# A change to a kernel

A Trainium2 kernel in Tile. Each change is traced through the code before it is run; then its result is given, and at the end why.

## The inputs

From the reference program:

~~~python
D_MODEL = 1024
BATCH = 1
SEQ = 256
DEPTH = 1
CHUNK = 64
CONV_K = 4
GDN_HEADS = D_MODEL // 128
GDN_DK = 128
GDN_DV = 128
GDN_QK = GDN_HEADS * GDN_DK
GDN_V = GDN_HEADS * GDN_DV
GDN_CONV_CH = 2 * GDN_QK + GDN_V
SSD_P = 64
SSD_HEADS = D_MODEL // SSD_P
SSD_G = 2
SSD_N = 128
SSD_INNER = SSD_HEADS * SSD_P
SSD_BC = SSD_G * SSD_N
SSD_CONV_CH = SSD_INNER + 2 * SSD_BC
MIX_WIDTH = GDN_V + SSD_INNER
IN_WIDTH = GDN_CONV_CH + GDN_V + 2 * GDN_HEADS + SSD_INNER + SSD_CONV_CH + SSD_HEADS
N_EXPERTS = 32
TOP_K = 4
D_FF = D_MODEL
SWIGLU_ALPHA = 1.702
SWIGLU_LIMIT = 7.0
EXPERT_BLOCK = 128
EPS = 1e-6
kernel_name = "hybrid_gdn_ssd_moe_adaln_block"
_first_inputs = setup_inputs
_narrow_inputs = setup_inputs
~~~

The reference program's inputs, by name, type and shape:

~~~text
x: float32 [1, 256, 1024]
c: float32 [1, 1024]
ada_w: float32 [1, 1024, 6144]
ada_b: float32 [1, 6144]
norm1_g: float32 [1, 1024]
norm2_g: float32 [1, 1024]
w_in: float32 [1, 1024, 6688]
gdn_conv_w: float32 [1, 4, 3072]
gdn_a_log: float32 [1, 8]
gdn_dt_bias: float32 [1, 8]
gdn_norm_g: float32 [1, 128]
ssd_conv_w: float32 [1, 4, 1536]
ssd_conv_b: float32 [1, 1536]
ssd_a_log: float32 [1, 16]
ssd_dt_bias: float32 [1, 16]
ssd_d: float32 [1, 16]
ssd_norm_g: float32 [1, 1024]
w_out: float32 [1, 2048, 1024]
router_w: float32 [1, 1024, 32]
router_b: float32 [1, 32]
moe_w_gu: float32 [1, 32, 1024, 2048]
moe_b_gu: float32 [1, 32, 2048]
moe_w_down: float32 [1, 32, 1024, 1024]
moe_b_down: float32 [1, 32, 1024]
final_g: float32 [1024]
~~~

## The kernel

This version passes the check below. Parts that the changes do not touch are left out, as marked.

~~~python
from contextlib import ExitStack, nullcontext
import concourse.bass as bass
import concourse.tile as tile
from concourse import mybir
from concourse._compat import with_exitstack
import concourse._compat as _compat
def _warn_once_fixed(msg, *args, **kwargs):
    pass
_compat.warn_once_per_call_stack = _warn_once_fixed
_compat.log.warn_once_per_call_stack = _warn_once_fixed
try:
    import concourse.bass as _b
    _b.log.warn_once_per_call_stack = _warn_once_fixed
except Exception:
    pass
FT = mybir.dt.float32
I32 = mybir.dt.int32
BF = mybir.dt.bfloat16
FR = mybir.dt.float32r
AF = mybir.ActivationFunctionType
OP = mybir.AluOpType
PSUM = bass.MemoryType.PSUM
AX = mybir.AxisListType
D = 1024
KT = D // 128
SEQ = 256
NH = 8
NS = 16
NE = 32
EPS = 1e-6
CAP = 64
XCAP = 32
XMAX = (SEQ - CAP) // XCAP
RING = 5
SLOTS = ("g", "odd", "c", "w", "s1", "yh", "yl", "even", "xd", "s2", "s3", "w", "w", "w", "w", "hh", "hl", "wh", "wl",
         "xT")
@with_exitstack
def trunk_kernel(ctx: ExitStack, tc: tile.TileContext, x, c, ada_w, ada_b, norm1_g, norm2_g, w_in,
# ... lines 39 to 42 left out
    V, S, T, G = nc.vector, nc.scalar, nc.tensor, nc.gpsimd
    dbg = dbg or {}
    def dump(name, ap):
        if name in dbg:
            nc.gpsimd.dma_start(dbg[name], ap)
    const = ctx.enter_context(tc.tile_pool(name="const", bufs=1))
    ring = ctx.enter_context(tc.tile_pool(name="ring", bufs=1, reuse_waits="tile"))
    front = ExitStack()
    gd = front.enter_context(tc.tile_pool(name="gdn", bufs=1))
    fr = front.enter_context(tc.tile_pool(name="front", bufs=1))
    fc = front.enter_context(tc.tile_pool(name="frontc", bufs=1))
    ps = front.enter_context(tc.tile_pool(name="psum", bufs=1, space=PSUM))
    ps2 = front.enter_context(tc.tile_pool(name="psum2", bufs=1, space=PSUM))
    def slot(tag, name, dt=FT, size=2048):
        return ring.tile([128, size], dt, name=name, tag=tag, bufs=RING if tag == "w" else 1)
    def load(src, shape, tag="w", after=None, chain=False):
        w = slot(tag, "w")
        n = 1
        for s in shape:
            n *= s
        v = w[:, :n]
        if len(shape) == 2:
            v = v.rearrange("p (a b) -> p a b", a=shape[0])
        with tc.issue_after(after.ins) if after else nullcontext():
            ins = nc.sync.dma_start(v, src)
        return (v, ins) if chain else v
    def pmm():
        return ps2.tile([128, 512], FT, name="mm", tag="mm", bufs=2)
    def pg():
        return ps.tile([128, 512], FT, name="g", tag="g", bufs=4)
    def piv():
        return ps2.tile([128, 2, 512], FT, name="iv", tag="iv", bufs=1)
    def ts(t):
        return slice(t * 128, t * 128 + 128)
    crows = fc.tile([8, 128], FT)
    nc.sync.dma_start(crows, c.rearrange("o (a p) -> (o a) p", p=128))
    ROW = {}
    def load_rows(tile_, col0, queue, what):
        r = 0
        for name, ap, n in what:
            queue.dma_start(tile_[r:r + n], ap.rearrange("o (a p) -> (o a) p", p=128))
            ROW[name] = col0 + r
            r += n
    rows = fc.tile([56, 128], FT)
    load_rows(rows, 0, nc.sync, (("n1", norm1_g, 8), ("ab", ada_b, 48)))
    xt = const.tile([128, 2, D], FT)
# ... lines 89 to 94 left out
    def part(tag, off, shape):
        if tag not in parts:
            parts[tag] = slot(tag, "t_" + tag)
        n = 1
        for d in shape:
            n *= d
        v = parts[tag][:, off:off + n]
        names = "abcd"[:len(shape)]
        return v if len(shape) == 1 else v.rearrange("p (" + " ".join(names) + ") -> p " + " ".join(names),
                                                     **{k: d for k, d in zip(names[1:], shape[1:])})
    BC = part("s3", 0, [4, SEQ])
    whs, wls = slot("wh", "whs", FR), slot("wl", "wls", FR)
    nth = {}
    def turn(name):
        nth[name] = 1 - nth.get(name, 1)
        return nth[name]
    taken = [0]
    def tmp(n, dt=FT):
        taken[0] += n
        v = scratch[:, taken[0] - n:taken[0]]
        return v if dt is FT else v.bitcast(dt)
# ... lines 116 to 121 left out
    rows2 = const.tile([48, 128], FT)
    load_rows(rows2, 64, nc.gpsimd, (("n2", norm2_g, 8), ("scb", ssd_conv_b, 12), ("sng", ssd_norm_g, 8),
                                     ("gng", gdn_norm_g, 1), ("fg", final_g.rearrange("(o d) -> o d", o=1), 8)))
    wbd = fc.tile([128, KT, 32], FT)
    nc.gpsimd.dma_start(wbd[:, :, 0:16], w_in[:, :, 4096:4112].rearrange("o (k p) n -> p (o k) n", p=128))
    nc.gpsimd.dma_start(wbd[:, :, 16:32], w_in[:, :, 6672:6688].rearrange("o (k p) n -> p (o k) n", p=128))
    prow = fc.tile([1, 96], FT)
    r0 = 0
    PR = {}
# ... lines 131 to 139 left out
    rw = fc.tile([128, KT, NE], FT)
    nc.gpsimd.dma_start(rw, router_w.rearrange("o (k p) e -> p (o k) e", p=128))
    ident = const.tile([128, 128], FT)
    V.tensor_scalar(ident, ji, 0.0, None, op0=OP.is_equal)
    incl = fc.tile([128, 128], FT)
    V.tensor_scalar(incl, ji, 0.0, None, op0=OP.is_ge)
    after = fc.tile([128, 128], FT)
    V.tensor_scalar(after, ji, 0.0, None, op0=OP.is_lt)
    before = fc.tile([128, 128], FT)
    V.tensor_scalar(before, ji, 0.0, None, op0=OP.is_gt)
    ones = fc.tile([128, 128], FT)
    V.memset(ones, 1.0)
    half = fc.tile([128, 2, 128], FT)
# ... lines 153 to 155 left out
    colc = fc.tile([128, 4], FT)
# ... lines 157 to 160 left out
    quarter = fc.tile([128, 128], FT)
# ... lines 162 to 165 left out
    V.tensor_scalar(s64, pcol_i, 63, None, op0=OP.bitwise_and)
    x64 = tmp(64, I32)
    V.tensor_tensor(x64, l64, s64, op=OP.bitwise_xor)
    l64f = const.tile([128, 64], FT)
# ... lines 170 to 174 left out
    incl64 = fc.tile([128, 64], FT)
    V.tensor_tensor(incl64, l64f, s64f, op=OP.is_ge)
    id64 = fc.tile([128, 64], FT)
    V.tensor_tensor(id64, l64f, s64f, op=OP.is_equal)
    lt64 = tmp(64)
    V.tensor_tensor(lt64, l64f, s64f, op=OP.is_lt)
    after_b = fc.tile([128, 128], FT)
# ... lines 182 to 186 left out
    for b in (1, 2, 4, 8, 16, 32):
        V.tensor_scalar(lvl, x64f, float(b), None, op0=OP.is_ge)
        m = fc.tile([128, 64], FT, name=f"mls{b}")
        V.scalar_tensor_tensor(m, x64f, float(2 * b), lvl, op0=OP.is_lt, op1=OP.mult)
        mls[b] = m
        if b == 1:
            m1sl = fc.tile([128, 64], FT)
            V.tensor_tensor(m1sl, m, incl64, op=OP.mult)
        V.tensor_tensor(m, m, lt64, op=OP.mult)
    def rsqrt(v, shape, pool, name):
        y = pool.tile(shape, FT, name=name + "y")
        t = pool.tile(shape, FT, name=name + "t")
        yi = y.bitcast(I32)
        V.tensor_scalar(yi, v.bitcast(I32), 1, None, op0=OP.logical_shift_right)
        V.tensor_scalar(yi, yi, -1.0, float(0x5F3759DF), op0=OP.mult, op1=OP.add)
        for it in range(3):
            V.tensor_tensor(t, y, y, op=OP.mult)
            V.scalar_tensor_tensor(t, t, -0.5, v, op0=OP.mult, op1=OP.mult)
            V.scalar_tensor_tensor(y, t, 1.5, y, op0=OP.add, op1=OP.mult)
        return y
    cact = fc.tile([128, KT], FT)
    cth = fc.tile([128, KT], FT)
# ... lines 209 to 212 left out
    V.tensor_scalar(cact, cact, 0.5, None, op0=OP.mult)
    cols = fc.tile([128, 128], FT)
    def to_cols(r, n, c0):
        p = pg()
        T.transpose(p[:, :n], r[:n], ident[:n, :n])
        V.tensor_copy(cols[:, c0:c0 + n], p[:, :n])
    to_cols(rows, 56, 0)
    def col(name, n):
        return cols[:, ROW[name]:ROW[name] + n]
    def row_bcast(p, r, n, start):
        src, r = (rows2[:37], r - 64) if r >= 64 else (rows[:56], r)
        m = src.shape[0]
        for i in range(n):
            T.matmul(p[:, ts(i)], ident[:m, r + i:r + i + 1].to_broadcast([m, 128]), src,
                     start=start, stop=start or i == n - 1)
    A1 = fc.tile([128, KT], FT)
    sh1 = fc.tile([128, KT], FT)
    A2 = const.tile([128, KT], FT)
    sh2 = const.tile([128, KT], FT)
    g1b = fc.tile([128, D], FT)
    g2p = {cap: const.tile([128, D * cap // 128], FT, name=f"g2p{cap}") for cap in (CAP, XCAP)}
    units, issued, done, oacc = [], [0], [0], []
    class Job:
        def __init__(self, unit, i):
            self.unit, self.i = unit, i
        def split(self):
# ... lines 239 to 246 left out
            for r in (slice(0, q), slice(q, 2 * q)):
                self.last = G.tensor_tensor(wl[:, r], w[:, r], wh[:, r], op=OP.subtract)
            if i:
                u.w = None
                issue(u.n + 1 + RING)
        def mm(self, part):
            self.unit.mm(self, part)
        def post(self):
            self.unit.post(self)
    class Win:
        def __init__(self, c0, *use):
            self.c0, self.use = c0, use
            self.jobs = [Job(self, i) for i in range(2)]
        def load(self):
            self.w = load(win_src[:, :, self.c0:self.c0 + 256], [KT, 256])
        def half(self, i):
            return self.w[:, :, ts(i)]
        def shaped(self, v):
            return v.rearrange("p (k m) -> p k m", k=KT)
        def mm(self, job, part):
            wh, wl = self.shaped(job.wh), self.shaped(job.wl)
            if part == 0:
                job.p = pmm()[:, :SEQ]
            for k in range(part * KT // 2, (part + 1) * KT // 2):
                for j, (a, b) in enumerate(((wh, 0), (wh, 1), (wl, 0))):
                    T.matmul(job.p, a[:, k], hs[b][:, k], start=(k == 0 and j == 0), stop=(k == KT - 1 and j == 2))
        def post(self, job):
            self.use[job.i](job.p)
    class Ada:
        def __init__(self, c0, finish):
            self.c0, self.finish = c0, finish
            self.jobs = []
        def load(self):
            self.w = load(ada_src[:, :, self.c0:self.c0 + 256], [KT, 256])
# ... lines 281 to 297 left out
    def ada_cols(u, dst):
        p = pg()
        for i in range(2):
            T.matmul(p[:, i:i + 1], u.a[:, ts(i)], u.over[:, 0:1], start=True, stop=True)
        V.tensor_tensor(dst, p[:, 0:2], col("ab", 48)[:, u.c0 // 128:u.c0 // 128 + 2], op=OP.add)
    def ada_rows(u, dst):
        p = pg()
        T.matmul(p[:, :256], u.over, u.a, start=True, stop=False)
        row_bcast(p, ROW["ab"] + u.c0 // 128, 2, False)
        for d, r in dst:
            S.activation(d, p[r, :256], AF.Copy)
    class Wout:
        def __init__(self, nn, kp):
            self.nn, self.kp = nn, kp
            self.jobs = [Job(self, i) for i in range(2)]
        def load(self):
            self.w = load(wout_src[:, 4 * self.kp:4 * self.kp + 4, self.nn * 512:self.nn * 512 + 512], [4, 512])
        def half(self, i):
            return self.w[:, 2 * i:2 * i + 2]
        def shaped(self, v):
            return v.rearrange("p (k m) -> p k m", k=2)
# ... lines 319 to 333 left out
        def post(self, job):
            if self.kp == 3 and job.i == 1:
                residual(self.nn)
    def issue(n):
        while issued[0] < min(n, len(units)):
            units[issued[0]].load()
            issued[0] += 1
# ... lines 341 to 367 left out
    def finish_ada(kind, c0, dst):
        u = Ada(c0, None)
        u.finish = lambda: kind(u, dst)
        return u
    pieces = []
# ... lines 373 to 377 left out
    for j in range(4):
        dst = []
        for cap in (CAP, XCAP):
            i, c0 = divmod(256 * j, D * cap // 128)
            r = slice(i * cap, i * cap + cap)
            dst.append((g2p[cap][r, c0:c0 + 256], r))
        pieces.append(finish_ada(ada_rows, 5 * D + 256 * j, dst))
    def conv(p, wc, bias, dst):
        acc = part("c", 1024 + turn("cacc") * SEQ, [SEQ])
        S.activation(acc, p, AF.Identity, bias=(0.0 if bias is None else bias), scale=wc(3))
        for s in (1, 2, 3):
            V.scalar_tensor_tensor(acc[:, s:], p[:, :SEQ - s], wc(3 - s), acc[:, s:], op0=OP.mult, op1=OP.add)
        th = part("c", 512 + turn("cth") * SEQ, [SEQ])
        S.activation(th, acc, AF.Tanh)
        if len(dst.shape) == 3:
            th, acc = (v.rearrange("p (c l) -> p c l", l=64) for v in (th, acc))
        V.scalar_tensor_tensor(dst, th, 1.0, acc, op0=OP.add, op1=OP.mult)
    def gate2(p, dst):
        th = part("c", 512 + turn("cth") * SEQ, [SEQ])
        S.activation(th, p, AF.Tanh, scale=0.5)
        if len(dst.shape) == 3:
            th, p = (v.rearrange("p (c l) -> p c l", l=64) for v in (th, p))
        V.scalar_tensor_tensor(dst, th, 1.0, p, op0=OP.add, op1=OP.mult)
    held = {}
    def hold(key, make):
        if key not in held:
            held[key] = make()
        return held[key]
    def pair_tile(pr, name):
        return part(("even", "odd")[pr % 2], ("kT", "qT", "vT", "zp").index(name) * 512, [4, 2, 64])
    def gdn_win(pr, kind):
        base = {"kT": 1024, "qT": 0, "vT": 2048, "zp": 3072}[kind]
        def use(hp):
            ct = (base + 256 * pr) // 128 + hp
            def f(p):
                dst = pair_tile(pr, kind)[:, :, hp]
                if kind == "zp":
                    gate2(p, dst)
                else:
                    conv(p, lambda j: cwg[:, j * 24 + ct:j * 24 + ct + 1], None, dst)
            return f
        return Win(base + 256 * pr, use(0), use(1))
    def ssd_win(c0, dst):
        def use(i):
            ct = (c0 - 5136) // 128 + i
            return lambda p: conv(p, lambda j: cws[:, j * 12 + ct:j * 12 + ct + 1], cbs[:, ct:ct + 1], dst(i))
        return Win(c0, use(0), use(1))
    def gate_tile(qd):
        return part("even", (3, 2, 0, 1)[qd] * 512, [2, SEQ])
    def ssd_gate(qd):
        def use(i):
            return lambda p: gate2(p, gate_tile(qd)[:, i])
        return Win(4112 + 256 * qd, use(0), use(1))
    def xT_(i):
        return hold("xT", lambda: slot("xT", "xT").rearrange("p (i m) -> p i m", i=8))[:, i]
    pairs = [[gdn_win(pr, kind) for kind in ("kT", "qT", "vT", "zp")] for pr in range(4)]
    xbc = [ssd_win(6160 + 256 * b, lambda i, b=b: BC[:, 2 * b + i]) for b in range(2)]
    xbc += [ssd_win(5136 + 256 * b, lambda i, b=b: xT_(2 * b + i)) for b in range(4)]
    order = pairs[0] + pairs[1] + xbc[0:2] + pairs[2] + xbc[2:4] + pairs[3] + xbc[4:6]
    order += [ssd_gate(qd) for qd in range(4)]
# ... lines 438 to 449 left out
    ss1 = fc.tile([128, 2], FT)
# ... lines 451 to 458 left out
    for k2 in range(KT // 2):
# ... lines 460 to 470 left out
        for i in range(2):
# ... lines 472 to 474 left out
            S.activation(hs[0][:, k], hT[:, k], AF.Copy)
            V.tensor_tensor(hs[1][:, k], hT[:, k], hs[0][:, k], op=OP.subtract)
    dump("hT", hT)
    to_cols(rows2, 37, 64)
    cwg = fc.tile([128, 96], FT)
# ... lines 480 to 482 left out
    cws = fc.tile([128, 48], FT)
# ... lines 484 to 486 left out
    cbs = fc.tile([128, 12], FT)
    V.tensor_scalar(cbs, col("scb", 12), 0.5, None, op0=OP.mult)
    gng = fc.tile([128, 1], FT)
    V.tensor_scalar(gng, col("gng", 1), 0.5, None, op0=OP.mult)
    sng = fc.tile([128, 8], FT)
    V.tensor_scalar(sng, col("sng", 8), 0.5, None, op0=OP.mult)
    pb = fc.tile([128, 96], FT)
# ... lines 494 to 496 left out
    def halves(dst, src):
        sv = src.rearrange("p (i h) -> p i h", h=2)
        V.tensor_copy(dst[0:64], sv[0:64, :, 0])
        V.tensor_copy(dst[64:128], sv[64:128, :, 1])
    alh = fc.tile([128, 4], FT)
    halves(alh, pb[:, PR["al"]])
    dbh = fc.tile([128, 4], FT)
    halves(dbh, pb[:, PR["db"]])
    dcol = fc.tile([128, 8], FT)
    halves(dcol, pb[:, PR["sd"]])
    nal = fc.tile([128, 4], FT)
    S.activation(nal, alh, AF.Exp)
    V.tensor_scalar(nal, nal, -1.0, None, op0=OP.mult)
    nals = fc.tile([128, 16], FT)
# ... lines 511 to 513 left out
    S.activation(wbh[:, 0], wbd, AF.Copy)
    V.tensor_tensor(wbh[:, 1], wbd, wbh[:, 0], op=OP.subtract)
    p = pg()
    for k in range(KT):
        for j, (a, b) in enumerate(((0, 0), (0, 1), (1, 0))):
            T.matmul(p[0:32, :SEQ], wbh[:, a, k], hs[b][:, k], start=(k == 0 and j == 0), stop=(k == KT - 1 and j == 2))
    bd = fr.tile([32, 4, 2, 64], FT, name="bd", tag="otmp", bufs=2)
# ... lines 521 to 525 left out
    sp = fc.tile([128, 48], FT)
    beta = fc.tile([128, 4, 4], FT)
# ... lines 528 to 538 left out
    V.tensor_scalar(beta, beta, 1.0, None, op0=OP.add)
    V.reciprocal(beta, beta)
    ab_ = fc.tile([128, 48], FT)
    V.scalar_tensor_tensor(ab_, sp, -1.0, sp, op0=OP.mult, op1=OP.max)
    ee = fc.tile([128, 48], FT)
    S.activation(ee, ab_, AF.Exp, scale=-1.0)
    s1 = fc.tile([128, 48], FT)
    V.tensor_scalar(s1, ee, 2.0, None, op0=OP.add)
    V.reciprocal(s1, s1)
    V.tensor_tensor(s1, s1, ee, op=OP.mult)
    s2 = fc.tile([128, 48], FT)
    V.tensor_tensor(s2, s1, s1, op=OP.mult)
    pl = fc.tile([128, 48], FT)
# ... lines 552 to 554 left out
    V.scalar_tensor_tensor(pl, pl, 2.0, s1, op0=OP.add, op1=OP.mult)
    V.scalar_tensor_tensor(sp, sp, 0.0, pl, op0=OP.max, op1=OP.add)
    gg = fc.tile([128, 4, 4], FT)
# ... lines 558 to 560 left out
    sa = fc.tile([128, 2, 16], FT)
# ... lines 562 to 566 left out
    kd = fc.tile([128, 4, 4], FT)
    cd = fc.tile([128, 2, 4, 4], FT)
    dec0 = fc.tile([128, 16], FT)
# ... lines 570 to 585 left out
    def bc64(m):
        return m[:, None, :].to_broadcast([128, 4, 64])
    def c4(v):
        return v.rearrange("p (c l) -> p c l", c=4)
    def gdn_pair(pr):
# ... lines 591 to 604 left out
        DT = part("g", 512, [4, 64])
        S.activation(DT, c4(pd[:, :256]), AF.Exp)
        V.tensor_tensor(DT, DT, bc64(incl64), op=OP.mult)
        kk = gd.tile([128, 4], FT, name="kk", bufs=2)
        V.tensor_scalar(kk, pd[:, 256:260], EPS, None, op0=OP.add)
        rk = rsqrt(kk, [128, 4], gd, "rk")
        rinv = gd.tile([128, 4], FT, name="rinv", bufs=2)
        V.tensor_tensor(rinv, kk, rk, op=OP.mult)
        aa = gd.tile([128, 4], FT, name="aa", bufs=2)
        V.tensor_tensor(aa, rk, rk, op=OP.mult)
# ... lines 615 to 617 left out
        def scores(p, r):
            for ch in range(4):
                for hp in range(2):
                    T.matmul(p[hp * 64:hp * 64 + 64, ch * 64:ch * 64 + 64], kT[:, ch, hp], r[:, ch, hp],
                             start=True, stop=True)
# ... lines 623 to 625 left out
        N = part("s3", 1024, [4, 64])
        V.tensor_tensor(N, c4(p[:, 0:256]), aD, op=OP.mult)
        N1 = part("g", 1024, [4, 64])
        V.tensor_tensor(N1, N, bc64(m1sl), op=OP.mult)
        Q = Qb[pr % 2]
        eg = gd.tile([128, 4, 2, 64], FT, name="eg")
# ... lines 632 to 662 left out
        def each(f):
            for i in range(2):
                for bank, hp in ((0, 0), (1, 1), (0, 1), (1, 0)):
                    f(bank, 2 * bank + i, slice(hp * 64, hp * 64 + 64), i)
        XZ = part("s2", 0, [2, 2, 2, 64])
        p = piv()
        each(lambda bk, ch, s, i: T.matmul(p[s, bk, i * 64:i * 64 + 64], N1[s, ch], id64[s],
                                           start=True, stop=True))
        idb = id64[:, None, None, :].to_broadcast([128, 2, 2, 64])
        V.tensor_tensor(XZ[:, :, 1], idb, N1.rearrange("p (b i) l -> p b i l", b=2), op=OP.subtract)
        V.tensor_tensor(XZ[:, :, 0], idb, p[:, :, 0:128].rearrange("p b (i l) -> p b i l", i=2), op=OP.subtract)
        next(extra)
        yield
        for b in (2, 4, 8, 16, 32):
            Y = part("g", 1024, [4, 64])
            p = piv()
            each(lambda bk, ch, s, i: T.matmul(p[s, bk, i * 64:i * 64 + 64], N[s, ch], XZ[s, bk, 0, i],
                                               start=True, stop=True))
            V.tensor_tensor(Y.rearrange("p (b i) l -> p b i l", b=2),
# ... lines 682 to 686 left out
            if b < 32:
                each(lambda bk, ch, s, i: T.matmul(p[s, bk, i * 64:i * 64 + 64], XZ[s, bk, 1, i], Y[s, ch],
                                                   start=True, stop=True))
            each(lambda bk, ch, s, i: T.matmul(p[s, bk, 128 + i * 64:128 + i * 64 + 64], Y[s, ch],
                                               XZ[s, bk, 1, i], start=True, stop=True))
            if b < 32:
                xv = XZ.rearrange("p b x i l -> p b (x i l)")
                V.tensor_tensor(xv, xv, p[:, :, 0:256], op=OP.subtract)
            else:
                for hp in range(2):
                    s = slice(hp * 64, hp * 64 + 64)
                    V.tensor_tensor(Zb[s].rearrange("p (b i) l -> p b i l", b=2)[:, :, :, hp * 64:hp * 64 + 64],
                                    XZ[s, :, 1], p[s, :, 128:256].rearrange("p b (i l) -> p b i l", i=2),
                                    op=OP.subtract)
            yield
        pO = pg()
        St = None
        for ch in range(4):
            if ch:
# ... lines 706 to 708 left out
                R = part("g", 1664 + ch % 2 * 128, [128])
                V.tensor_tensor(R, Vr[:, ch], p[:, :128], op=OP.subtract)
                yield
            else:
                R = Vr[:, 0]
# ... lines 714 to 738 left out
        osq = gd.tile([128, 4, 128], FT, name="osq", tag="eg")
# ... lines 740 to 747 left out
        vv = gd.tile([128, 4], FT, name="vv", bufs=2)
# ... lines 749 to 759 left out
        V.tensor_tensor(yf, yf, p, op=OP.mult)
        for hp in range(2):
            S.activation(c4(ygs[0][:, 2 * pr + hp]), y[:, :, hp], AF.Copy)
            V.tensor_tensor(c4(ygs[1][:, 2 * pr + hp]), y[:, :, hp], c4(ygs[0][:, 2 * pr + hp]), op=OP.subtract)
        yield
    def run(gen, upto, steps):
        left = 2 * (upto - done[0])
        owed = 0.0
        for _ in gen:
            owed += left / steps
            while owed >= 1:
                next(filler, None)
                owed -= 1
        while done[0] < upto:
            next(filler)
        next(filler, None)
# ... lines 776 to 780 left out
    def ssd():
# ... lines 782 to 785 left out
        CB = part("s1", 0, [4, 128])
# ... lines 787 to 804 left out
        for g in range(2):
            hs_ = slice(8 * g, 8 * g + 8)
            xe = gd.tile([128, 8, 64], FT, name="xe", tag="eg")
# ... lines 808 to 813 left out
        for qd in range(4):
# ... lines 815 to 857 left out
            if qd % 2:
                sn = gd.tile([128, 4], FT, name="sn")
                V.tensor_copy(sn, pn[:, 8 * g:8 * g + 4])
                V.tensor_tensor(sn, sn, pn[:, 8 * g + 4:8 * g + 8], op=OP.add)
                s4 = gd.tile([128, 2], FT, name="s4")
# ... lines 863 to 869 left out
                for ct in range(4 * g, 4 * g + 4):
                    V.scalar_tensor_tensor(xT[:, ct], xT[:, ct], sng[:, ct:ct + 1], p[:, 0:256],
                                           op0=OP.mult, op1=OP.mult)
                    S.activation(yss[0][:, ct], xT[:, ct], AF.Copy)
                    V.tensor_tensor(yss[1][:, ct], xT[:, ct], yss[0][:, ct], op=OP.subtract)
                yield
    ygs = [slot(tag, "ygs", FR).rearrange("p (k m) -> p k m", k=8) for tag in ("yh", "yl")]
    bias3 = const.tile([96, 3 * D], BF)
# ... lines 878 to 880 left out
    for j in range(3):
        bp = fr.tile([96, D], BF, name=f"bias{j}", tag="otmp", bufs=2)
        V.tensor_copy(bp, bf)
        if j < 2:
            V.tensor_tensor(bf, bf, bp, op=OP.subtract)
        for i in range(3):
            nc.scalar.dma_start(bias3[32 * j:32 * j + 32, i * D:i * D + D], bp[32 * i:32 * i + 32])
# ... lines 888 to 891 left out
    rwA = fc.tile([128, KT, NE], FT)
# ... lines 893 to 896 left out
    crow = fc.tile([128, NE], FT)
# ... lines 898 to 900 left out
    id3 = const.tile([96, NE], BF)
    for j in range(3):
        V.tensor_copy(id3[32 * j:32 * j + 32], ident[0:NE, 0:NE])
    slots = {}
    for cap in (CAP, XCAP):
        slots[cap] = const.tile([128, 128], FT, name=f"slots{cap}")
        for i in range(128 // cap):
            V.tensor_copy(slots[cap][:, i * cap:i * cap + cap], l64f[:, :cap])
    odd = const.tile([128, 2], FT, name="odd")
# ... lines 910 to 912 left out
    ss2 = fc.tile([128, 2, 2], FT)
    late = {}
    def residual(n):
# ... lines 916 to 920 left out
        for t in range(2):
            o = fr.tile([128, 512], FT, name="otmp", tag="otmp", bufs=2)
            V.tensor_tensor(o, oacc[n][t], g1b[:, ns], op=OP.mult)
            V.tensor_tensor(xt[:, t, ns], xt[:, t, ns], o, op=OP.add)
            S.activation(o, xt[:, t, ns], AF.Square, accum_out=ss2[:, t, n:n + 1])
            p = pg()
            for i in range(4):
                T.transpose(p[:, ts(i)], xt[:, t, n * 512 + i * 128:n * 512 + (i + 1) * 128], ident)
            S.activation(x1T[:, 4 * n:4 * n + 4, ts(t)], c4(p), AF.Copy)
            for k in range(4 * n, 4 * n + 4):
                T.matmul(plg[:, n * 64 + t * 32:n * 64 + t * 32 + 32], x1T[:, k, ts(t)], rwA[:, k],
                         start=(k == 4 * n), stop=(k == 4 * n + 3))
    run(ssd(), 60, 22)
    for _ in filler:
        pass
    plg = late["plg"]
    dump("x1", xt)
    s2s = fc.tile([128, 2], FT)
    V.tensor_reduce(s2s, ss2, op=OP.add, axis=AX.X)
    V.tensor_scalar(s2s, s2s, 1.0 / D, EPS, op0=OP.mult, op1=OP.add)
    rs2 = rsqrt(s2s, [128, 2], const, "n2s")
    def rt(name, n=NE, pool=fc):
        return pool.tile([128, 2, n], FT, name=name)
    lg = rt("lg")
    for t in range(2):
        V.scalar_tensor_tensor(lg[:, t], plg[:, t * 32:t * 32 + 32], rs2[:, t:t + 1], crow, op0=OP.mult, op1=OP.add)
        V.scalar_tensor_tensor(lg[:, t], plg[:, 64 + t * 32:96 + t * 32], rs2[:, t:t + 1], lg[:, t],
                               op0=OP.mult, op1=OP.add)
    m8 = fc.tile([128, 2, 8], FT)
    for t in range(2):
        V.max(m8[:, t], lg[:, t])
    thr = m8[:, :, 3:4].to_broadcast([128, 2, NE])
    gt = rt("gt", pool=const)
    V.tensor_tensor(gt, lg, m8[:, :, 0:1].to_broadcast([128, 2, NE]), op=OP.subtract)
    S.activation(gt, gt, AF.Exp)
    sel = rt("sel")
    V.tensor_tensor(sel, lg, thr, op=OP.is_gt)
    ngt = fc.tile([128, 2], FT)
    V.tensor_reduce(ngt, sel, op=OP.add, axis=AX.X)
    eqs = rt("eqs")
    V.tensor_tensor(eqs, lg, thr, op=OP.is_equal)
    eq = rt("eq")
    V.tensor_copy(eq, eqs)
    V.tensor_tensor(eq[:, :, 0:1], eq[:, :, 0:1], ngt[:, :, None], op=OP.add)
    cum = rt("cum")
    for t in range(2):
        V.tensor_tensor_scan(cum[:, t], ones[:, :NE], eq[:, t], 0.0, op0=OP.mult, op1=OP.add)
    V.scalar_tensor_tensor(eqs, cum, 4.0, eqs, op0=OP.is_le, op1=OP.mult)
    V.tensor_tensor(sel, sel, eqs, op=OP.add)
    p = pg()
    T.matmul(p[:, 0:32], before, sel[:, 0], start=True, stop=True)
    T.matmul(p[:, 32:64], before, sel[:, 1], start=True, stop=False)
    T.matmul(p[:, 32:64], ones, sel[:, 0], start=False, stop=True)
    for t in range(2):
        T.matmul(p[0:32, 64:96], ones[:, 0:32], sel[:, t], start=(t == 0), stop=(t == 1))
    pos = rt("pos", pool=const)
    V.scalar_tensor_tensor(pos, p[:, :64].rearrange("p (t e) -> p t e", t=2), 1.0, sel, op0=OP.add, op1=OP.mult)
    V.tensor_scalar(pos, pos, -1.0, None, op0=OP.add)
    V.tensor_tensor(gt, gt, sel, op=OP.mult)
    den = fc.tile([128, 2], FT)
    V.tensor_reduce(den, gt, op=OP.add, axis=AX.X)
    V.reciprocal(den, den)
    V.tensor_tensor(gt, gt, den[:, :, None].to_broadcast([128, 2, NE]), op=OP.mult)
    dump("lg", lg)
    dump("gt", gt)
    dump("pos", pos)
    nblk = fc.tile([1, NE], I32)
    V.tensor_scalar(nblk, p[0:1, 64:96], float(CAP), float(XCAP - 1 - CAP), op0=OP.max, op1=OP.add)
    xblk = const.tile([1, NE], I32)
    V.tensor_scalar(xblk, nblk, XCAP.bit_length() - 1, None, op0=OP.arith_shift_right)
    front.close()
    mk = ctx.enter_context(tc.tile_pool(name="moe", bufs=2, reuse_waits="tile"))
    pm = ctx.enter_context(tc.tile_pool(name="pmoe", bufs=1, space=PSUM, reuse_waits="tile"))
    pa = ctx.enter_context(tc.tile_pool(name="pacc", bufs=1, space=PSUM, reuse_waits="tile"))
    gu_src = moe_w_gu.rearrange("o e (k p) n -> p (o e) k n", p=128)
    dn_src = moe_w_down.rearrange("o e (k p) n -> p (o e) k n", p=128)
    pacc = [pa.tile([128, 2, 512], FT, name=f"acc{t}") for t in range(2)]
    def pw(tag="pw"):
        return pm.tile([128, 512], FT, name=tag, tag=tag)
    seq = [(e, i) for e in range(n_static) for i in range(12)]
    W, fetched = {}, [None]
    def fetch(n):
        while len(W) < min(n, len(seq)):
            e, i = seq[len(W)]
            src = gu_src[:, e, i] if i < 8 else dn_src[:, e, 2 * i - 16:2 * i - 14]
            W[e, i], fetched[0] = load(src, [2 * D] if i < 8 else [2, D], SLOTS[len(W) % len(SLOTS)], fetched[0], True)
    class Block:
        def __init__(self, e, cap=CAP):
            self.e, self.cap = e, cap
            self.parts = 128 // cap
            self.wid = D // self.parts
            self.nt = self.wid // 128
        def rows(self, j):
            return slice(j * self.cap, (j + 1) * self.cap)
        def cols(self, j):
            return slice(j * self.wid, (j + 1) * self.wid)
        def pick(self, pcol, gcol):
            self.P = mk.tile([128, 2, CAP], FT, name="P")[:, :, :self.cap]
            self.PG = mk.tile([128, 2, 128], FT, name="PG")
            sl = slots[self.cap]
            for t in range(2):
                V.tensor_scalar(self.P[:, t], sl[:, :self.cap], pcol(t), rs2[:, t:t + 1], op0=OP.is_equal, op1=OP.mult)
                V.tensor_scalar(self.PG[:, t], sl, pcol(t), gcol(t), op0=OP.is_equal, op1=OP.mult)
        def gather(self):
            p = pw()
            for t in range(2):
                for h in range(self.parts):
                    T.matmul(p[self.rows(h), :self.wid], self.P[:, t], xt[:, t, self.cols(h)],
                             start=(t == 0), stop=(t == 1))
            self.xg = mk.tile([128, 512], FT, name="xg", tag="ye", bufs=1)[:, :self.wid]
            S.activation(self.xg, p[:, :self.wid], AF.Copy)
        def features(self):
            p = pw()
            nt, cap = self.nt, self.cap
            for i in range(nt):
                T.transpose(p[:, ts(i)], self.xg[:, ts(i)], ident)
            self.xe = xe = mk.tile([128, KT, CAP], FT, name="xe")[:, :, :cap]
            V.tensor_tensor(xe.rearrange("p (h i) m -> p h i m", i=nt),
                            p[:, :self.wid].rearrange("p (i h m) -> p h i m", i=nt, m=cap),
                            A2[:, :, None].to_broadcast([128, KT, cap]).rearrange("p (h i) m -> p h i m", i=nt),
                            op=OP.mult)
            V.tensor_tensor(xe, xe, sh2[:, :, None].to_broadcast([128, KT, cap]), op=OP.add)
            p = pw("pU")
            for t in range(2):
                T.transpose(p[:, ts(t)], self.PG[:, t], ident)
            pt = p[:, :256].rearrange("p (t m) -> p t m", t=2)
            if self.parts == 2:
                QT = mk.tile([128, 2, 128], FR, name="QT", bufs=3)
                V.tensor_scalar(QT, pt, 0.0, None, op0=OP.is_gt)
                self.QT = [QT, QT]
            else:
                self.QT = [mk.tile([128, 2, 128], FR, name=f"QT{i}", bufs=1) for i in range(2)]
                for i in range(2):
                    V.tensor_scalar(self.QT[i], pt, 0.0, odd[:, i:i + 1], op0=OP.is_gt, op1=OP.mult)
            self.gs = mk.tile([128, 1], FT, name="gs", bufs=3)
            V.tensor_reduce(self.gs, p[:, :256], op=OP.add, axis=AX.X)
        def gate_up(self):
            e, wid = self.e, self.wid
            self.pG = pw("pG")[:, :wid]
            self.pU = pw("pU")[:, :wid]
            idcol = id3[:, e:e + 1].to_broadcast([96, self.cap])
            quads = [(pp[self.rows(j)], o + j * wid) for pp, o in ((self.pG, 0), (self.pU, D))
                     for j in range(self.parts)]
            for dst, o in quads:
                T.matmul(dst, idcol, bias3[:, o:o + wid], start=True, stop=False)
            for k in range(KT):
                for dst, o in quads:
                    self.last = T.matmul(dst, self.xe[:, k], W[e, k][:, o:o + wid], start=False, stop=(k == KT - 1))
        def swiglu(self):
            self.ga = ga = mk.tile([128, 512], FT, name="ga", bufs=1)[:, :self.wid]
            V.tensor_scalar(ga, self.pG, 7.0, None, op0=OP.min)
            th = mk.tile([128, 512], FT, name="th", bufs=1)[:, :self.wid]
            S.activation(th, ga, AF.Tanh, scale=0.851)
            up = mk.tile([128, 512], FT, name="up", bufs=1)[:, :self.wid]
            V.tensor_scalar(up, self.pU, 7.0, -7.0, op0=OP.min, op1=OP.max)
            V.scalar_tensor_tensor(ga, th, 1.0, ga, op0=OP.add, op1=OP.mult)
            V.scalar_tensor_tensor(ga, up, 1.0, ga, op0=OP.add, op1=OP.mult)
        def hidden(self):
            p = pw("pG")
            for i in range(self.nt):
                T.transpose(p[:, ts(i)], self.ga[:, ts(i)], ident)
            self.hT = mk.tile([128, 4, 128], FT, name="hTe", bufs=1)[:, :self.nt]
            S.activation(self.hT, p[:, :self.wid].rearrange("p (i m) -> p i m", i=self.nt), AF.Copy, scale=0.5)
        def down(self):
            e, wid = self.e, self.wid
            self.pY = pY = pw("pY" if self.cap == CAP else "pw")[:, :wid]
            idcol = id3[:, e:e + 1].to_broadcast([96, self.cap])
            for n in range(self.parts):
                T.matmul(pY[self.rows(n)], idcol, bias3[:, 2 * D + n * wid:2 * D + (n + 1) * wid],
                         start=True, stop=False)
            for k in range(KT):
                for n in range(self.parts):
                    T.matmul(pY[self.rows(n)], self.hT[:, k % self.nt, self.rows(k // self.nt)],
                             W[e, 8 + k // 2][:, k % 2, self.cols(n)], start=False, stop=(k == KT - 1))
        def result(self):
            wid = self.wid
            ye = mk.tile([128, 512], FT, name="ye", tag="ye", bufs=1)[:, :wid]
            V.scalar_tensor_tensor(ye, self.pY, self.gs, g2p[self.cap], op0=OP.mult, op1=OP.mult)
            self.yh = mk.tile([128, 512], FR, name="yh", bufs=1)[:, :wid]
            S.activation(self.yh, ye, AF.Copy)
            self.yl = mk.tile([128, 512], FR, name="yl", bufs=1)[:, :wid]
            V.tensor_tensor(self.yl, ye, self.yh, op=OP.subtract)
        def scatter(self):
            for t in range(2):
                for n in range(self.parts):
                    c = n * self.wid
                    half_ = slice(c // 512 * 64, c // 512 * 64 + 64)
                    dst = pacc[t][:, c // 512, c % 512:c % 512 + self.wid]
                    for part in (self.yh, self.yl):
                        T.matmul(dst, self.QT[n % 2][half_, t], part[half_], start=False,
                                 stop=part is self.yl, skip_group_check=True)
    GROUP = 4
    def extra_blocks(e):
        return nc.values_load_multi_w_load_instructions(xblk[0:1, e:min(e + GROUP, NE)], min_val=0, max_val=XMAX)
    fetch(len(SLOTS))
    for t in range(2):
        for n in range(2):
            T.matmul(pacc[t][:, n], ident, xt[:, t, n * 512:n * 512 + 512], start=True, stop=True)
    cur = Block(0)
    cur.pick(lambda t: pos[:, t, 0:1], lambda t: gt[:, t, 0:1])
    cur.gather()
    nxs = extra_blocks(0)[1]
    cur.features()
    prev = None
    for e in range(n_static):
        fetch(12 * e + len(SLOTS))
        nxt = Block(e + 1) if e + 1 < n_static else None
        if nxt:
            nxt.pick(lambda t: pos[:, t, e + 1:e + 2], lambda t: gt[:, t, e + 1:e + 2])
        pc = mk.tile([128, 2, 1], FT, name="pc")
        V.tensor_scalar(pc, pos[:, :, e:e + 1], float(XCAP - CAP), None, op0=OP.add)
        if e and e % GROUP == 0:
            nxs = extra_blocks(e)[1]
        nx = nxs[e % GROUP]
        with tc.If(nx > 0):
            with tc.For_i(0, nx, 1):
                V.tensor_scalar(pc, pc, float(XCAP), None, op0=OP.subtract)
                blk = Block(e, XCAP)
                blk.pick(lambda t: pc[:, t], lambda t: gt[:, t, e:e + 1])
                blk.gather()
                blk.features()
                blk.gate_up()
                blk.swiglu()
                blk.hidden()
                blk.down()
                blk.result()
                blk.scatter()
        if prev:
            prev.result()
        cur.gate_up()
        cur.swiglu()
        if prev:
            with tc.issue_after(cur.last.ins):
                prev.scatter()
        if nxt:
            with tc.issue_after(cur.last.ins):
                nxt.gather()
        cur.hidden()
        if nxt:
            nxt.features()
        cur.down()
        prev = cur
        cur = nxt
    if prev:
        prev.result()
        prev.scatter()
    fgb = slot("w", "fgb")[:, :D]
    for n in range(2):
        p = pw()
        row_bcast(p, ROW["fg"] + 4 * n, 4, True)
        S.activation(fgb[:, n * 512:(n + 1) * 512], p, AF.Copy)
    o2 = out.rearrange("b (t p) d -> p (b t) d", p=128)
    junk = slot("w", "junk")[:, :D]
    for t in range(2):
        a = pacc[t].rearrange("p n d -> p (n d)")
        ss = mk.tile([128, 1], FT, name=f"fss{t}", bufs=1)
        S.activation(junk, a, AF.Square, accum_out=ss)
        V.tensor_scalar(ss, ss, 1.0 / D, EPS, op0=OP.mult, op1=OP.add)
        rf = rsqrt(ss, [128, 1], mk, f"rf{t}")
        o = slot("w", "o")[:, :D]
        for n in range(2):
            ns = slice(n * 512, n * 512 + 512)
            V.scalar_tensor_tensor(o[:, ns], a[:, ns], rf, fgb[:, ns], op0=OP.mult, op1=OP.mult)
            nc.sync.dma_start(o2[:, t, ns], o[:, ns])
_INS = ['x', 'c', 'ada_w', 'ada_b', 'norm1_g', 'norm2_g', 'w_in', 'gdn_conv_w', 'gdn_a_log', 'gdn_dt_bias',
        'gdn_norm_g', 'ssd_conv_w', 'ssd_conv_b', 'ssd_a_log', 'ssd_dt_bias', 'ssd_d', 'ssd_norm_g', 'w_out',
        'router_w', 'router_b', 'moe_w_gu', 'moe_b_gu', 'moe_w_down', 'moe_b_down', 'final_g']
_OUTS = [((1, 256, 1024), 'float32')]
def kernel(**inputs):
    import numpy as _np
    import concourse.bacc as _bacc
    from concourse.bass_utils import run_bass_kernel_spmd as _run
    nc = _bacc.Bacc("TRN2", target_bir_lowering=False, num_devices=1)
    arrays, args = {}, []
    for name in _INS:
        a = _np.ascontiguousarray(inputs[name])
        arrays[f"in_{name}_dram"] = a
        args.append(nc.dram_tensor(f"in_{name}_dram", a.shape, mybir.dt.from_np(a.dtype), kind="ExternalInput").ap())
    for i, (shape, dtype) in enumerate(_OUTS):
        dt = mybir.dt.from_np(_np.dtype(dtype))
        args.append(nc.dram_tensor(f"out_{i}_dram", shape, dt, kind="ExternalOutput").ap())
    with tile.TileContext(nc) as tc:
        trunk_kernel(tc, *args)
    r = _run(nc, [arrays], core_ids=[0])
    return r.results[0]["out_0_dram"]
~~~

## The check

Each version is built for the chip and then run in the instruction-level simulator with its race detector on. The run must end, and the outputs must be finite and agree with the reference within bounds. A version can fail by a data race, a semaphore race, a deadlock, NaN or inf, wrong values, a read of memory that it has not written, or a refusal by the build. The simulator fills memory that was never written with NaN and refuses most reads of bytes that still belong to an earlier tile. Tile gives a tile its slot at its first write; tiles of one tag take their slots in the order in which the code first writes them, while other ready work may be reordered; a deadlock over slots is found when the kernel is built. The race detector takes semaphore waits and drains, with what follows from them, as order. Queue order serves between TensorE's matmuls and transposes, except in the row-tile case below; on another engine it does not order a compute instruction's write after an earlier compute instruction's read, whatever the distance. It also counts as data races, when nothing orders them, two engines on one PSUM bank and 32-partition quadrant, reads included; two matmuls from different row tiles of one tiling mode into one bank and quadrant; and two Pool instructions in which different Q7 cores both read or both write the same 16 partitions, the cores being counted from each operand's start partition. A wait on an engine's compute instruction covers its earlier compute instructions. Most reads of SBUF or PSUM bytes last written under another tensor's name are refused, padding included.

## Change 1, to the kernel above

~~~diff
--- before.py
+++ after.py
@@ -1122,6 +1122,18 @@
     nxs = extra_blocks(0)[1]
     cur.features()
     prev = None
+    def extra_block(e, pc):
+        V.tensor_scalar(pc, pc, float(XCAP), None, op0=OP.subtract)
+        blk = Block(e, XCAP)
+        blk.pick(lambda t: pc[:, t], lambda t: gt[:, t, e:e + 1])
+        blk.gather()
+        blk.features()
+        blk.gate_up()
+        blk.swiglu()
+        blk.hidden()
+        blk.down()
+        blk.result()
+        blk.scatter()
     for e in range(n_static):
         fetch(12 * e + len(SLOTS))
         nxt = Block(e + 1) if e + 1 < n_static else None
@@ -1133,18 +1145,10 @@
             nxs = extra_blocks(e)[1]
         nx = nxs[e % GROUP]
         with tc.If(nx > 0):
-            with tc.For_i(0, nx, 1):
-                V.tensor_scalar(pc, pc, float(XCAP), None, op0=OP.subtract)
-                blk = Block(e, XCAP)
-                blk.pick(lambda t: pc[:, t], lambda t: gt[:, t, e:e + 1])
-                blk.gather()
-                blk.features()
-                blk.gate_up()
-                blk.swiglu()
-                blk.hidden()
-                blk.down()
-                blk.result()
-                blk.scatter()
+            extra_block(e, pc)
+            with tc.If(nx > 1):
+                with tc.For_i(1, nx, 1):
+                    extra_block(e, pc)
         if prev:
             prev.result()
         cur.gate_up()
~~~

### Trace

1. The hunks.
 - Hunk 1 adds `def extra_block(e, pc)` after `prev = None`. It holds the old loop body: the subtract on `pc`, then `pick` to `scatter`. It touches moe tags `pc`, `P`, `PG`, `ye`, `xe`, `QT0`, `QT1`, `gs`, `ga`, `th`, `up`, `hTe`, `yh`, `yl`, PSUM tags `pw`, `pG`, `pU`, and `pacc`.
 - Hunk 2 replaces `For_i(0, nx, 1)` under `tc.If(nx > 0)` by one straight-line call, then `tc.If(nx > 1)` around `For_i(1, nx, 1)` with a second call. The block is therefore emitted twice per expert.

2. Hunk 1, names. `extra_block` uses `Block`, `gt`, `V` and `XCAP`, all defined earlier, and takes `e` and `pc` as parameters. Each lambda is called inside `pick` at once, so it sees the right `e`. No operand, engine or shape differs from the removed body, so legality per instruction is unchanged. `blk` is local, and nothing outside read it.

3. Trip count and the value of `pc`. Before the If, `pc = pos + (32 - 64) = pos - 32`.
 - nx = 0: both versions run nothing.
 - nx = 1: old, i = 0, `pc = pos - 64`. New: the peeled call gives `pos - 64`, and the inner If is skipped.
 - nx = 3: old gives pos-64, pos-96, pos-128. New: peeled pos-64, then i = 1 gives pos-96 and i = 2 gives pos-128.
 - nx = 6 (`XMAX = (256-64)//32 = 6`): peeled call plus i = 1..5, six blocks; the last has pos - 224, covering positions 224 to 255.
 The loop index is unused in the body. `nx > 1` guards the loop, so even a loop that tests at its bottom makes nx-1 ≥ 1 trips. The counts agree.

4. Slots of `P`. Could the second emitted block need a third slot? Live at the If: `nxt.P`, written by `nxt.pick` before the If and read by `nxt.gather` after it. `cur.P` was last read by `cur.gather`, already written earlier in the code. `bufs=2`: `nxt.P` one, the peeled `P` the other. The loop's `P` comes third, while `nxt.P` cannot be released yet, because its reader stands after the If. Under a strict rotation the third would fall on `nxt.P` and wait for ever. Tile, however, takes slots from a free pool, and the peeled `P` is last read by its own `gather`, which precedes the inner If. The slot it leaves is the free one. `PG` runs the same way: `nxt.PG` is held until `nxt.features`, and the peeled `PG` ends at the transposes in its `features`. No cycle follows with a free pool.

5. Slots of `xe`, `gs` and `QT`. `xe` has two: `cur.xe` is held until `cur.gate_up` after the If; the peeled `xe` ends at its own `gate_up`; the loop's takes that slot. `gs` has three: `prev.gs` (read by `prev.result` after the If), `cur.gs`, and the peeled one, which ends at its `result`. The loop's `gs` takes that third slot. `QT` (three) is used only when `parts == 2`; with cap 32, parts is 4 and `QT0`, `QT1` are taken, one slot each. Their last reader is the peeled `scatter`, written before the loop's `features`. Peak use stays as it was with one block in flight.

6. Tags with one slot. `ye` holds `xg`, then `ye`. In the peeled block `xg` ends at the transposes, and `ye` ends at the subtract into `yl`. The loop's `xg` waits on that. `yh` and `yl` end at the peeled `scatter`. `ga`, `th`, `up`, `hTe` end inside the block. Every release depends on instructions earlier in the code than the waiting write, so waits point backwards only.

7. PSUM. `pm` has four tags of one bank, `pacc` four banks: eight. `prev.pY` is still held across the If, read by `prev.result` afterwards. Does a block touch it? `pw("pY" if self.cap == CAP else "pw")` with cap 32 picks `pw`, so no. In the peeled block `pw` serves gather, features and down in turn; its last reader is the `scalar_tensor_tensor` in `result`. The loop's gather writes `pw` after that reader releases it. The former back-edge barrier no longer separates block 0 from block 1, but the tile dependency supplies the semaphore; the loop's own back edge separates later trips.

8. Row tiles into `pacc`. For cap 32, wid 256: n = 0,1 go to bank 0 with `half_` 0:64; n = 2,3 go to bank 1 with rows 64:128. For cap 64: n = 0 bank 0 rows 0:64, n = 1 bank 1 rows 64:128. Each bank always sees the same row tile, whichever block runs, so removal of the barrier puts no two row tiles into one bank. The opening `ident` matmuls use all 128 rows and are unchanged.

9. Accumulation bits. `scatter` uses `start=False`. The Trainium skill's PSUM page says a matmul without the first flag adds where the bit is set; the `ident` matmuls with `start=True` set all 512 columns of each bank on all quadrants. The peeled scatters therefore add, and no added `start=True` touches these banks. In `pw`, `pG` and `pU`, each quadrant j has its own `start=True` and its own output rows of 32, so the cleared regions stay apart.

10. Weights. `W[e, k]` is read by two copies of the block and then by `cur`. `fetch(12*e + 20)` has issued through index 12e+19; a slot recurs after 20 loads, so these reuse at most index 12e-1, belonging to expert e-1. Expert e's eight gate/up pieces are held until `cur.gate_up`, its four down pieces until `cur.down`. A further reader inside the If comes before those, so no later release moves.

11. `pc` on VectorE. The peeled subtract writes `pc`, `pick` reads it, and the loop's subtract rewrites it. All are on VectorE, where queue order does not serve write-after-read for the detector. Tile tracks RAW and WAR on the tile and orders these itself, as no critical section is used.

12. Control flow. `tc.If` directly inside `tc.If` is new; For inside If stood before. `For_i(1, nx, 1)` has a nonzero start with a register end whose declared minimum is 0. The printed lines show no rule against either, and the Trainium skill does not say. The guard makes the range non-empty at run time. Neither `Else` nor a value from the branch is used. This remains a builder risk rather than a shown fault.

13. Weighing. Block counts, `pc`, slots, banks and weights all hold under the change. The riskiest new access is the loop copy's `P` while `nxt.P` occupies the other slot; it is closed by the peeled `gather`, the last reader of the peeled `P`, before the inner If. What remains is slot choice in nested control flow (deadlock) or a builder refusal. The forecast is a pass.

Verdict before the run: it passes the check (chance of passing: 75 in 100).

### Result

The version deadlocked.

~~~text
DeadlockException: Deadlock detected!
Tile pY_5573 (needed by I-5574, InstMatmult from kernel.py::1089) is waiting for a slot of tag 'pY' (without tag= or offset=, a tile's tag is its name) of pool 'pmoe' (bufs=1); all of that tag's slots are held by pY_5061.
Tile pc_5622 (needed by I-5623, InstTensorScalarPtr from kernel.py::1143) is waiting for a slot of tag 'pc' (without tag= or offset=, a tile's tag is its name) of pool 'moe' (bufs=2); all of that tag's slots are held by pc_4612, pc_5110.
Tile P_4616 (needed by I-4614, BassTileConditionalBlock from kernel.py::1147) is waiting for a slot of tag 'P' (without tag= or offset=, a tile's tag is its name) of pool 'moe' (bufs=2); only 1 of that tag's slots is held (by P_4606), but this control-flow block can't start until as many are free as its body uses.
Tile w_5080 (needed by I-5081, InstDMACopy from kernel.py::67) is waiting for a slot of tag 'g' of pool 'ring' (bufs=1); all of that tag's slots are held by w_4493.
If the tiles on a line above must be live at the same time, raise bufs= for their tag or give some of them another tag.
  line 1206, in kernel: with tile.TileContext(nc) as tc:
~~~

## Trying a fix

The third line decides: conditional block I-4614 wants P_4616, one of two slots of tag `P` is held by P_4606, and the block cannot start until its body's whole need is free. P_4606 is `nxt.P`, released only after `nxt.gather`, which stands behind the `tc.If`. Calling `extra_block` twice makes two `Block` objects, hence two `P` tiles: two slots needed, one free. Step 4 counted one, expecting reuse inside the body. The `pc`, `pY` and ring waits follow from the stalled block. The same slip awaits `PG` (`nxt.PG` held), `xe` (`cur.xe`) and, of three slots, `gs` (`prev.gs`, `cur.gs`). Both copies must use one tile of each tag. Sharing one `Block` does that without more SBUF; raising `bufs` would cost space, most for `xe`.

~~~diff
--- before.py
+++ after.py
@@ -1016,6 +1016,7 @@
             return slice(j * self.wid, (j + 1) * self.wid)
         def pick(self, pcol, gcol):
-            self.P = mk.tile([128, 2, CAP], FT, name="P")[:, :, :self.cap]
-            self.PG = mk.tile([128, 2, 128], FT, name="PG")
+            if not hasattr(self, "P"):
+                self.P = mk.tile([128, 2, CAP], FT, name="P")[:, :, :self.cap]
+                self.PG = mk.tile([128, 2, 128], FT, name="PG")
             sl = slots[self.cap]
             for t in range(2):
@@ -1035,5 +1036,7 @@
             for i in range(nt):
                 T.transpose(p[:, ts(i)], self.xg[:, ts(i)], ident)
-            self.xe = xe = mk.tile([128, KT, CAP], FT, name="xe")[:, :, :cap]
+            if not hasattr(self, "xe"):
+                self.xe = mk.tile([128, KT, CAP], FT, name="xe")[:, :, :cap]
+            xe = self.xe
             V.tensor_tensor(xe.rearrange("p (h i) m -> p h i m", i=nt),
                             p[:, :self.wid].rearrange("p (i h m) -> p h i m", i=nt, m=cap),
@@ -1053,5 +1056,6 @@
                 for i in range(2):
                     V.tensor_scalar(self.QT[i], pt, 0.0, odd[:, i:i + 1], op0=OP.is_gt, op1=OP.mult)
-            self.gs = mk.tile([128, 1], FT, name="gs", bufs=3)
+            if not hasattr(self, "gs"):
+                self.gs = mk.tile([128, 1], FT, name="gs", bufs=3)
             V.tensor_reduce(self.gs, p[:, :256], op=OP.add, axis=AX.X)
         def gate_up(self):
@@ -1123,7 +1127,6 @@
     cur.features()
     prev = None
-    def extra_block(e, pc):
+    def extra_block(blk, e, pc):
         V.tensor_scalar(pc, pc, float(XCAP), None, op0=OP.subtract)
-        blk = Block(e, XCAP)
         blk.pick(lambda t: pc[:, t], lambda t: gt[:, t, e:e + 1])
         blk.gather()
@@ -1146,8 +1149,9 @@
         nx = nxs[e % GROUP]
         with tc.If(nx > 0):
-            extra_block(e, pc)
+            blk = Block(e, XCAP)
+            extra_block(blk, e, pc)
             with tc.If(nx > 1):
                 with tc.For_i(1, nx, 1):
-                    extra_block(e, pc)
+                    extra_block(blk, e, pc)
         if prev:
             prev.result()
~~~

The outer body now asks for one slot each of `P`, `PG`, `xe` and `gs`, exactly what is free. The other tags in which it makes tiles have one slot and already served several tiles in one body. The loop rewrites tiles made outside it, as it already does with `pc`, and Tile orders those writes after the peeled readers. SBUF totals stay put. The remaining risk is a hidden limit of the nested `tc.If` or of single-slot tags across it; a pass is likely. Chance of passing: 82 in 100.

The patched version passed the check.

The pass confirms that one free slot per tag suffices; it was not run on a chip. The patch cures the fault and keeps the peel, but its four tiles stay held through the inner If. No run tested the `PG`, `xe` and `gs` guards alone. "Both copies must use one tile" is too strong: more slots could serve. "exactly what is free" fails at e = 0, where `prev` is None and two `gs` slots are free. "already served several tiles in one body" holds only for `ye`, `pw`, `pG` and `pU`; the other single-slot tags served one tile each in the old body.

## Why change 1 failed

The rule that decides the case is in the message: a control-flow block starts only when as many slots are free as its body uses. The message prints no count for the body, but it says that only one of the two slots of `P` is held. One free slot was therefore too few, and the body is charged two, although the peeled copy's last reader precedes the loop.

Before the change the body made one tile of `P`, and one free slot was enough. Its tags with several tiles, `ye`, `pw`, `pG` and `pU`, had one slot each.

On a chip. The build stops while the instructions are being ordered, so no program exists and nothing reaches a chip.

The trace in hindsight. Step 4 went wrong: "The slot it leaves is the free one." It assumed that a slot freed by the peeled `gather` could serve the loop's `P` inside the same outer If, without checking how a conditional block obtains slots. Tile schedules everything inside an `If` as a discrete unit, and the message adds that the slots must be free before the block starts.

Step 5's "Peak use stays as it was with one block in flight" rests on the same reuse within the unit for `xe` and `gs`, which the message does not list. Step 6's tags have one slot each, so a body cannot be charged more than one; the old body already made two tiles of `ye` and three of `pw` that way and passed. Step 13 repeated step 4's error: it called the loop copy's `P` "closed by the peeled `gather`". Step 12 called the nesting a builder risk but counted no slots; the patched version keeps that nesting and passes, so neither the nested If nor `For_i(1, nx, 1)` was the fault.

To carry over. When a change adds tiles to the body of a Tile control-flow block, as by writing it twice inside one `If`, count for each tag the slots its tiles take together, at most `bufs`, against those free at the block's start, with tiles held across the block subtracted.
